# A change to a kernel

A Trainium2 kernel in raw Bass. Each change is traced through the code before it is run; then its result is given, and at the end why.

## The inputs

From the reference program:

~~~python
D_MODEL = 1024
BATCH = 1
SEQ = 512
DEPTH = 2
DEC_BATCH = 8
DEC_SEQ = 1
PAST_LEN = 1024
PAGE_SIZE = 128
HEAD_DIM = 64
ROT_DIM = HEAD_DIM // 4
ROPE_THETA = 500000.0
NSA_HEADS = 8
NSA_GROUPS = 2
NSA_HPG = NSA_HEADS // NSA_GROUPS
CMP_STRIDE = 16
CMP_BLOCK = 2 * CMP_STRIDE
SEL_BLOCK = 64
TOP_N = 16
WINDOW = 512
SB_HEADS = 4
FOX_HEADS = 4
FORGET_BIAS_INIT = 3.0
Q_BLOCK = 128
NSA_W = NSA_HEADS * HEAD_DIM
NSA_KV_W = NSA_GROUPS * HEAD_DIM
SB_W = SB_HEADS * HEAD_DIM
FOX_W = FOX_HEADS * HEAD_DIM
N_IN = NSA_W + 6 * NSA_KV_W + 3 * NSA_HEADS + 3 * SB_W + 3 * FOX_W + FOX_HEADS + 3 * D_MODEL
D_FF = ((8 * D_MODEL + 3 * 256 - 1) // (3 * 256)) * 256
SEL_FORCE_SCORE = 1.0e4
NEG_INF = -1.0e30
RMS_EPS = 1e-6
kernel_name = 'nsa_stickbreak_fox_hybrid_step'
~~~

The reference program's inputs, by name, type and shape:

~~~text
x_prompt: float32 [1, 512, 1024]
x_sample: float32 [8, 1, 1024]
cache_nsa_cmp_kv: float32 [2, 80, 128, 2, 2, 64]
cache_nsa_sel_kv: float32 [2, 80, 128, 2, 2, 64]
cache_sb_kv: float32 [2, 80, 128, 2, 4, 64]
cache_fox_kv: float32 [2, 80, 128, 2, 4, 64]
cache_fox_logf: float32 [2, 80, 128, 4]
state_nsa_win_kv: float32 [2, 8, 512, 2, 2, 64]
page_table: int32 [8, 8]
norm_mix_g: float32 [2, 1024]
norm_ffn_g: float32 [2, 1024]
norm_final_g: float32 [1024]
w_in: float32 [2, 1024, 5916]
b_forget: float32 [2, 4]
cmp_pos: float32 [2, 32, 64]
w_cmp_k: float32 [2, 2048, 64]
w_cmp_v: float32 [2, 2048, 64]
w_up_nsa: float32 [2, 512, 1024]
w_up_sb: float32 [2, 256, 1024]
w_up_fox: float32 [2, 256, 1024]
w_out: float32 [2, 1024, 1024]
w_ffn_gate: float32 [2, 1024, 2816]
w_ffn_up: float32 [2, 1024, 2816]
w_ffn_down: float32 [2, 2816, 1024]
~~~

## The kernel

This version passes the check below. Parts that the changes do not touch are left out, as marked.

~~~python
import concourse.bass as bass
from concourse import mybir
from contextlib import ExitStack
import numpy as np
P = 128
D = 1024
KD = D // P
SEQ, NS = 512, 8
T = SEQ + NS
H2 = T // 2
TT = SEQ // P
DEPTH = 2
PAST, PAGE = 1024, 128
NPG = PAST // PAGE
NPOOL = NS * NPG * 5 // 4
DH = 64
G = 2
STRIDE, CBLK = 16, 32
NCP = SEQ // STRIDE - 1
NCS = PAST // STRIDE - 1
NBLK = PAST // 64
WIN = 512
DFF = 2816
NF = DFF // P
N_IN = 5916
NEG = -1.0e30
EPS = 1e-6
SCALE = DH ** -0.5
CMPK, CMPV, SELK, SELV, WINK, WINV, SBQ, SBK, SBV, FXQ, FXK, FXV = 4, 5, 6, 7, 8, 9, 10, 12, 14, 16, 18, 20
NT = 22
QTILES = (0, 1, 2, 3, SBQ, SBQ + 1, FXQ, FXQ + 1)
ROPE = (0, 1, 2, 3, CMPK, SELK, WINK)
NAT = (CMPK, CMPV, SELK, SELV, WINK, WINV, SBK, SBK + 1, SBV, SBV + 1, FXK, FXK + 1, FXV, FXV + 1)
NATV = (SELV, WINV, SBV, SBV + 1, FXV, FXV + 1)
# ... lines 35 to 41 stand in the diff
    _c += _w
NCONST = _c
NKEEP = CONST["mcausal"][0]
CHUNKS = ([("in", c) for c in range(6)] + [("cmp", 0)]
          + [x for h in range(2) for x in [("up", h)] + [("mg", h, b) for b in range(3)]]
          + [("out", 0), ("out", 1)] + [("ffn", j) for j in range(NF // 2)]
          + [("down", n, h) for n in range(4) for h in range(2)])
RING = 3
NCH = len(CHUNKS)
assert NCH % RING == 0
UNITS = ([("cmp", b, h) for b in range(NS) for h in range(2)] + [("selk", b, 0) for b in range(NS)]
         + [("wink", b, 0) for b in range(NS)]
         + [(k, b, h) for b in range(NS) for h in range(2) for k in ("fxk", "sbk")]
         + [u for b in range(NS) for u in [("selv", b, 0)] + [(k, b, h) for h in range(2) for k in ("fxv", "sbv")] + [("winv", b, 0)]])
NU = len(UNITS)
USLOTS = 6
NKU = UNITS.index(("selv", 0, 0))
KSTEPS = {"cmp": 2, "selk": 2, "wink": 1, "fxk": 2, "sbk": 2}
UT = (4, 5, 6, 7, 8, 9, 12, 13)
ACT_CHAIN, DVE_CHAIN = 12, 85
PAIRS = [("nsa", t) for t in range(4)] + [("fox", 0), ("fox", 1)]
SOFT = [(p, br) for p in range(4) for br in ("cmp", "sel", "win")] + [(4, "fox"), (5, "fox")]
ITEMS = [(u, i) for u in range(len(SOFT)) for i in range(TT)]
TURNS = [(u, j) for u in UNITS[2 * NS:NKU] for j in range(KSTEPS[u[0]])]
# ... lines 66 to 73 left out
def in_order():
    dec = [("sc", 0), ("sc", 1), ("sc", 2)]
    last = {u[0]: n for n, (u, j) in enumerate(TURNS) if u[0][0] != "p"}
    done = {last["selk"]: 0, last["wink"]: 1}
    for n in range(len(TURNS) - 2):
        dec.append(("turn_s", n))
        if n:
# ... lines 81 to 83 left out
            if n - 3 in done:
                dec.append(("weigh_s", done[n - 3]))
    n = len(TURNS) - 2
    dec += [("score_s", n - 1), ("news", 2), ("soft", 2), ("zs", 0)]
    val = [("weigh_s", 2), ("zs", 1), ("turn_s", n), ("zs", 2), ("turn_s", n + 1), ("zs", 3)]
    val += [("value_s", u) for u in range(NKU, NU)]
# ... lines 90 to 115 left out
        self.more = more
def w_dmas(ch):
    return {"cmp": 2, "up": 4, "ffn": 2}.get(ch[0], {("in", 0): 8, ("in", 2): 2}.get(ch, 1))
def u_dmas(u):
    return {"cmp": 4, "selk": 8, "selv": 8, "wink": 1, "winv": 1}.get(u[0], 4)
def layer_counts():
    items = len(ITEMS)
    ksteps = CMPT + len(TURNS)
    c = dict(sq_ready=2 * KD, sq_used=2 * KD, rs_ready=2, h_ready=2 * KD, x_upd=2 * KD,
             proj_ps=NT, proj_ev=NT, rot_ps=len(ROPE), rope_done=len(ROPE), nat_ps=len(NAT), nat_ev=len(NAT),
             new_ps=1, new_ev=1, gate_ps=1, gate_ev=1, gate_sig=1, lf_abs=1, lf_ln=1, lf_done=1, cum_ps=1, cum_ev=1,
             sig_dma=32, lf_in=16 * NS * NPG, out_dma=16 * (2 * len(NAT) + 2), q_ev=1, new_ready=1,
             ck_ps=1, ck_ev=1, cvt_ps=1, cvt_ev=1,
             kt_ps=ksteps, kt_ev=ksteps, cs_ps=8, cs_ev=8, cvs_ps=2, cvs_ev=2, wv_in=32, cmp_zero=2,
             s_ps=items, nm_ready=items, exp_done=items, rr_ready=items, p_scaled=items, pt_ps=2 * items,
             pt_ev_a=items, pt_ev_d=items, pv_done=len(SOFT), o_ev=8,
             sbz_ps=4, sb_ln=4, sb_sp=4, sbc_ps=4, sb_w=4, sb_pv=4,
# ... lines 133 to 139 stand in the diff
    f32, bf16, i32 = mybir.dt.float32, mybir.dt.bfloat16, mybir.dt.int32
    ALU, ACT, AX = mybir.AluOpType, mybir.ActivationFunctionType, mybir.AxisListType
    PER = layer_counts()
    ctx = ExitStack()
    with ctx:
        def sb(name, shape, dt=f32):
            return ctx.enter_context(nc.sbuf_tensor(name, shape, dt))
        xT = sb("xT", [P, KD, T])
        hT = sb("hT", [P, KD, T])
        PT = sb("PT", [P, NT, T])
        ring = sb("ring", [P, RING, 4096])
        ARENA = 6500
        arena = sb("arena", [P, ARENA])
        units = sb("units", [P, USLOTS, 1024])
        vnat = sb("vnat", [P, len(NATV), TT, P])
        cst = sb("cst", [P, NKEEP])
        maskb = sb("maskb", [P, 4 * P], bf16)
# ... lines 157 to 176 left out
        LF = sb("LF", [P, NPG, NS, 4])
# ... lines 178 to 184 left out
        pgt = sb("pgt", [1, NS * NPG], i32)
# ... lines 186 to 189 left out
        ps = ctx.enter_context(nc.psum_tensor("ps", [P, 8, 512], f32))
        def ar(at, *shape):
            n = int(np.prod(shape))
            v = arena[:, at:at + n]
            if len(shape) == 1:
                return v
            names = "abcd"[:len(shape)]
            return v.rearrange(f"p ({' '.join(names)}) -> p {' '.join(names)}", **dict(zip(names, shape)))
        posn = ar(5120, DEPTH, G, DH)[0:CBLK]
        sq, rs, rinv = ar(0, 2, T), ar(2 * T, T), ar(3 * T, T)
        ropet, knat, natS = ar(0, T), ar(T, len(NATV) + 2, TT * P), ar(T + 7 * 512 + 512, len(NAT), P)
        KC = ar(0, 2, 2, PAST)
        cvT = ar(4096, 2, NCS)
        WC = [ring[:, 2 * j, :].rearrange("p (l e) -> p l e", l=CBLK) for j in range(2)]
        PTb = ring[:, 0, :].rearrange("p (a b c) -> p a b c", a=2, b=TT)
        Pb = ring[:, 2, 0:2048].rearrange("p (a b c) -> p a b c", a=2, b=2)
        zt, spb, wb = (ring[:, 0, i * 1280:(i + 1) * 1280] for i in range(3))
# ... lines 207 to 212 stand in the diff
        sg = [vnat[:, :, :, :].rearrange("p a b c -> p (a b c)")[:, i * T:(i + 1) * T] for i in range(2)]
        dg = ar(4372, 3, 64)[0:64]
        DM, pcT, t17 = ar(4564, 160)[0:NS], ar(4724, 64)[0:64], ar(4788, 4, 20)[0:64]
        UP = ar(0, 12, T)
        fs = ar(0, 2, T)
        def C(name, rows=P):
            a, n = CONST[name]
            return cst[0:rows, a:a + n]
        identb, mcausal, mstrict, mcmpb = (maskb[:, i * P:(i + 1) * P] for i in range(4))
        ident, rot = C("ident"), C("rot")
        o0 = CONST["upper"][0]
        cum_fwd = cst[:, o0:o0 + 4 * P]
        o1 = CONST["ones"][0]
        cum_bwd = cst[:, o1:o1 + 8 * P]
        sems = {}
        for name in list(PER) + ["const_in", "const_ok", "xt_ps", "xt_in", "y_ps", "y_ev", "y_dma", "win_dma", "pg_in",
                                 "post_ps", "dve_chain", "act_chain", "init_z"] \
                + [f"w{i}" for i in range(RING)] + [f"u{i}" for i in range(USLOTS)]:
            sems[name] = ctx.enter_context(nc.semaphore(name))
        CREDIT = {"down_ps": PER["down_ps"], "v_used": PER["v_used"]}
# ... lines 233 to 246 left out
        def at(eng, name, l, n):
            assert n >= 1, name
            return count(eng, l, PER[name], n + CREDIT.get(name, 0) + BASE.get(name, 0))
        def apart(eng):
            value = regs[eng.engine]["value"]
            eng.reg_add(value, value, 1)
            eng.reg_mul(value, value, 2)
# ... lines 254 to 268 left out
        for n, u in enumerate(UNITS):
# ... lines 270 to 274 left out
        for n, u in enumerate(UNITS):
            if n < 2 * NS:
                unit_read.append(("kt_ps", 8 * (n // 4) + 4 + n % 4 + 1))
            elif n < NKU:
                unit_read.append(("kt_ps", CMPT + TURN_OF[u, KSTEPS[u[0]] - 1] + 1))
            else:
                unit_read.append(("v_used", n - NKU + 1))
# ... lines 282 to 285 left out
        def unit_in(eng, l, u):
            n = UNITS.index(u)
# ... lines 288 to 295 left out
        def _(sp):
# ... lines 297 to 299 left out
            dma(ar(0, TT, D), A["x_prompt"][0].rearrange("(t p) d -> p t d", p=P)).then_inc(sems["const_in"], 16)
            dma(ar(TT * D, D)[0:NS], A["x_sample"].rearrange("b s d -> (b s) d")).then_inc(sems["const_in"], 16)
# ... lines 302 to 315 left out
            def load_chunk(l, n):
# ... lines 317 to 323 left out
                def put(at, k, cols, src):
                    dma(slot[:, at:at + k * cols].rearrange("p (k n) -> p k n", k=k), src).then_inc(sem, 16)
# ... lines 326 to 334 left out
                elif ch[0] == "in":
                    c0 = (0, 512, 1024, 1304, 1816, 2328)[ch[1]]
                    put(0, KD, 512, w_in[:, :, c0:c0 + 512])
                elif ch[0] == "cmp":
                    compression(l, "w_cmp_k", slot, sem)
                elif ch[0] == "mg":
                    c0 = 2844 + ch[2] * D + ch[1] * 512
                    put(0, KD, 512, w_in[:, :, c0:c0 + 512])
                elif ch[0] == "up":
                    cs = slice(ch[1] * 512, ch[1] * 512 + 512)
# ... lines 345 to 352 left out
                elif ch[0] == "out":
                    put(0, KD, 512, A["w_out"][l].rearrange("(k p) n -> p k n", p=P)[:, :, ch[1] * 512:ch[1] * 512 + 512])
                elif ch[0] == "ffn":
                    for j, w in enumerate(("w_ffn_gate", "w_ffn_up")):
                        put(j * 2048, KD, 256, A[w][l].rearrange("(k p) n -> p k n", p=P)[:, :, ch[1] * 256:ch[1] * 256 + 256])
                else:
                    put(0, NF // 2, 256, A["w_ffn_down"][l].rearrange("(h k p) n -> h p k n", h=2, p=P)[ch[2]][:, :, ch[1] * 256:ch[1] * 256 + 256])
            page_regs = [sp.alloc_register(f"pages{i}") for i in range(NS * NPG // 2)]
            page_reg = sp.alloc_register("page")
            held = set()
            def load_unit(l, n):
                kind, b, h = UNITS[n]
# ... lines 365 to 370 left out
                def pages_known(first, n):
                    for k in range(first // 2, (first + n) // 2):
                        if k not in held:
                            held.add(k)
# ... lines 375 to 378 left out
                def rows(name):
# ... lines 380 to 384 left out
                if kind == "selk":
                    pages_known(b * NPG, NPG)
                    first = page(b * NPG)
                    if b == 0:
                        sp.wait_ge(sems["new_ready"], at(sp, "new_ready", Layer(0), 1))
                    for i in range(b * NPG, (b + 1) * NPG):
                        pg = page(i) if i > b * NPG else first
                        dma(LFP[i:i + 1, :], rows("cache_fox_logf")[bass.ds(l * NPOOL + pg, 1)]).then_inc(sems["lf_in"], 16)
                if kind in ("wink", "winv"):
                    c0 = 0 if kind == "wink" else P
# ... lines 395 to 397 left out
                else:
                    name, c0, cols = {"cmp": ("cache_nsa_cmp_kv", 0, 256), "selk": ("cache_nsa_sel_kv", 0, 128),
                                      "selv": ("cache_nsa_sel_kv", 128, 128), "fxk": ("cache_fox_kv", 0, 256),
                                      "fxv": ("cache_fox_kv", 256, 256), "sbk": ("cache_sb_kv", 0, 256),
                                      "sbv": ("cache_sb_kv", 256, 256)}[kind]
                    k = 1024 // cols
                    pages_known(b * NPG + h * k, k)
                    first = page(b * NPG + h * k)
                    free()
                    for j in range(k):
                        pg = page(b * NPG + h * k + j) if j else first
                        dma(slot[:, j * cols:(j + 1) * cols], rows(name)[l * NPOOL + pg][:, c0:c0 + cols]).then_inc(sem, 16)
            with sp.Fori(0, DEPTH) as l:
# ... lines 411 to 421 left out
                for n in range(USLOTS, NU):
# ... lines 423 to 427 left out
        def _(pe):
            mm = nc.tensor.matmul
            def tp(o, i, n):
                return nc.tensor.transpose(o, i, ident[0:n, 0:n])
            pe.sem_inc(sems["down_ps"], PER["down_ps"])
            pe.sem_inc(sems["v_used"], PER["v_used"])
            pe.wait_ge(sems["const_in"], 16 * 12)
            for k in range(KD):
                if k >= 2:
                    pe.wait_ge(sems["x_upd"], k - 1)
                for t in range(TT):
                    tp(ps[:, 2 * (k % 2), t * P:(t + 1) * P], ar(0, TT, D)[:, t, k * P:(k + 1) * P], P)
                tp(ps[:, 2 * (k % 2) + 1, 0:NS], ar(TT * D, D)[0:NS, k * P:(k + 1) * P], NS).then_inc(sems["xt_ps"], 1)
# ... lines 441 to 443 left out
            def norm(l, w):
                pe.wait_ge(sems["x_upd"], count(pe, l, PER["x_upd"], w * KD + KD - 2))
                for k in range(KD):
                    pe.wait_ge(sems["sq_ready"], at(pe, "sq_ready", l, w * KD + k + 1))
                    mm(ps[:, 0, 0:H2], C("ones")[:, 0:P], sq[:, k % 2, 0:H2], start=k == 0, stop=k == KD - 1)
                    mm(ps[:, 1, 0:H2], C("ones")[:, 0:P], sq[:, k % 2, H2:T], start=k == 0, stop=k == KD - 1).then_inc(sems["sq_used"], 1)
            def tile(b, pairs):
                n = len(pairs)
                for k, (w, a) in enumerate(pairs):
                    mm(ps[:, b, 0:H2], w, a[:, 0:H2], start=k == 0, stop=k == n - 1)
                    last = mm(ps[:, b + 1, 0:H2], w, a[:, H2:T], start=k == 0, stop=k == n - 1)
                return last
            def project(l):
                def post(i):
                    pe.wait_ge(sems["proj_ev"], at(pe, "proj_ev", l, i + 1))
                    if i in ROPE:
# ... lines 460 to 465 left out
                        mm(ps[:, 5, 0:H2], rot, PT[:, i, H2:T], start=True, stop=True).then_inc(sems["rot_ps"], 1)
# ... lines 467 to 477 left out
                for i in range(NT):
# ... lines 479 to 483 left out
                    for k in range(KD):
# ... lines 485 to 487 left out
                        last = mm(ps[:, 2 * (i % 2) + 1, 0:H2], w[:, k, j * P:(j + 1) * P], hT[:, k, H2:T], start=k == 0, stop=k == KD - 1)
                    last.then_inc(sems["proj_ps"], 1)
                    if i == WINV:
# ... lines 491 to 494 left out
                        for k in range(KD):
                            last = mm(ps[0:NS, 4, 264:292], hT[:, k, SEQ:T], w[:, k, 256:284], start=k == 0, stop=k == KD - 1)
# ... lines 497 to 504 left out
                for n, i in enumerate(NAT):
                    last = tp(ps[0:NS, n // 4, n % 4 * P:(n % 4 + 1) * P], PT[:, i, SEQ:T], P)
                last.then_inc(sems["new_ps"], 1)
            def cumulate(l):
                pe.wait_ge(sems["lf_done"], at(pe, "lf_done", l, 1))
                for t in range(TT):
                    last = mm(ps[0:4, 4, t * P:SEQ], lfn[:, t, :], cum_fwd[:, 0:SEQ - t * P], start=t == 0, stop=True, skip_group_check=True)
                last.then_inc(sems["cum_ps"], 1)
            def compress(l):
# ... lines 514 to 550 left out
                for q in range(4):
# ... lines 552 to 560 left out
                    apart(pe)
# ... lines 562 to 566 left out
            def heads(idx):
                kind, t = PAIRS[idx]
                return t if kind == "nsa" else FXQ + t
            def scores(l, n):
# ... lines 571 to 575 left out
                for hh in range(2):
                    r = slice(hh * DH, (hh + 1) * DH)
                    o = ps[:, hh, :]
                    q = PT[r, qt, i * P:(i + 1) * P]
                    if br == "cmp":
                        mm(o[:, 0:NCP], q, ckP[r, 0, 0:NCP], start=True, stop=True, skip_group_check=True)
                        last = mm(o[:, 0:NCP], identb, mcmpb[:, i * 32:i * 32 + NCP], start=False, stop=True, skip_group_check=True)
                        continue
                    kt = {"sel": SELK, "win": WINK}.get(br) or FXK + idx - 4
                    w = (i + 1) * P
                    mm(o[:, 0:w], q, PT[r, kt, 0:w], start=True, stop=True, skip_group_check=True)
                    if br == "fox":
                        h = 2 * (idx - 4) + hh
                        mm(o[:, 0:w], C("onehot", 4)[:, h * P:(h + 1) * P], ncum[:, 0:w], start=False, stop=True, skip_group_check=True)
                    last = mm(o[:, i * P:w], identb, mcausal, start=False, stop=True, skip_group_check=True)
# ... lines 591 to 605 left out
            def values(l, u):
# ... lines 607 to 612 left out
                for hh in range(2):
                    r = slice(hh * DH, (hh + 1) * DH)
                    o = ps[r, 3, :]
                    if br == "cmp":
                        last = mm(o, cvP[0:NCP, r], PTb[0:NCP, hh, 0, :], start=True, stop=True, skip_group_check=True)
                        continue
                    v = {"sel": 0, "win": 1}.get(br)
                    v = idx if v is None else v
                    for j in range(TT):
                        last = mm(o[:, j * P:SEQ], vnat[:, v, j, r], PTb[:, hh, j, j * P:SEQ], start=br == "fox" and j == 0,
                                  stop=True, skip_group_check=True)
# ... lines 624 to 626 left out
            def stick(l, hd):
                f, hh = hd // 2, hd % 2
                r = slice(hh * DH, (hh + 1) * DH)
# ... lines 630 to 634 left out
                for j in (0, 1, 3, 2):
                    w = SEQ - j * P
                    mm(zp[:, ZO[j]:ZO[j] + w], PT[r, SBK + f, j * P:(j + 1) * P], PT[r, SBQ + f, j * P:SEQ], start=j != 3, stop=True, skip_group_check=True)
                    last = mm(zp[:, ZO[j]:ZO[j] + P], identb, mstrict, start=False, stop=True, skip_group_check=True)
                last.then_inc(sems["sbz_ps"], 1)
            def behind(l, hd):
                pe.wait_ge(sems["sb_sp"], at(pe, "sb_sp", l, hd + 1))
                for j in range(TT):
                    w = SEQ - j * P
                    last = mm(zp[:, ZO[j]:ZO[j] + w], C("nupper"), spb[:, ZO[j]:ZO[j] + w], start=False, stop=True, skip_group_check=True)
                    for i in range(j + 1, TT):
                        w = SEQ - i * P
                        o = ZO[j] + (i - j) * P
                        last = mm(zp[:, o:o + w], C("nones"), spb[:, ZO[i]:ZO[i] + w], start=False, stop=True, skip_group_check=True)
                last.then_inc(sems["sbc_ps"], 1)
            def stick_v(l, hd):
                f, hh = hd // 2, hd % 2
                r = slice(hh * DH, (hh + 1) * DH)
# ... lines 653 to 655 left out
                for j in range(TT):
                    w = SEQ - j * P
                    last = mm(ps[r, 3, j * P:SEQ], vnat[:, 2 + f, j, r], wb[:, ZO[j]:ZO[j] + w], start=j == 0, stop=True, skip_group_check=True)
                last.then_inc(sems["sb_pv"], 1)
            def sc(l, part):
                if part == 0:
# ... lines 662 to 664 left out
                elif part == 1:
                    pe.wait_ge(sems["sc_p"], at(pe, "sc_p", l, 1))
                    apart(pe)
                    mm(ps[0:64, 5, 128:128 + 64], C("group", 64), pc[:, :], start=True, stop=True).then_inc(sems["pg_ps"], 1)
            def turn_s(l, n):
# ... lines 670 to 680 left out
                bank = ps[:, 4, :]
                if u[0][0] == "p" or u[0] == "lf":
                    apart(pe)
                if u[0] == "lf":
                    for h in range(4):
                        last = tp(bank[:, h * 64:(h + 1) * 64], LFP[:, h:512:4], 64)
                elif u[0] == "p_cmp":
                    last = tp(ps[0:NCS, 4, 0:64], pc[:, 0:NCS], 64)
                elif u[0] == "p_sel":
                    for i in range(NPG):
                        last = tp(bank[:, i * 64:(i + 1) * 64], SS[0:64, i * P:(i + 1) * P], 64)
                elif u[0] == "p_win":
                    for i in range(4):
                        last = tp(bank[:, i * 64:(i + 1) * 64], SW[0:64, i * P:(i + 1) * P], 64)
                elif u[0] == "p_fox":
                    for i in range(NPG):
                        last = tp(bank[:, i * 32:(i + 1) * 32], SF[0:32, i * P:(i + 1) * P], 32)
                elif u[0] == "p_new":
                    mm(ps[0:NS, 4, 0:64], C("row8", 64), dg[:, 0, :], start=True, stop=True)
                    mm(ps[0:NS, 4, 64:128], C("row8", 64), dg[:, 1, :], start=True, stop=True)
                    last = mm(ps[0:NS, 4, 128:160], C("row4", 32), dg[0:32, 2, 0:32], start=True, stop=True)
                else:
                    v = s.rearrange("p (j c) -> p j c", c={"selk": 128, "wink": 128}.get(u[0], 256))
                    for i in range(4):
                        if u[0] in ("selk", "wink"):
                            last = tp(bank[:, i * P:(i + 1) * P], v[:, 4 * j + i, :], P)
                        else:
                            last = tp(bank[:, i * P:(i + 1) * P], v[:, i, j * P:(j + 1) * P], P)
                last.then_inc(sems["kt_ps"], 1)
            def score_s(l, n):
# ... lines 711 to 713 left out
                kind, b, h = u
                pe.wait_ge(sems["kt_ev"], at(pe, "kt_ev", l, CMPT + n + 1))
                kt = KT[:, SCORE_OF[n] % 2, :]
                if kind == "selk":
                    last = mm(ps[0:64, 6 + j, :], qn[:, b, :], kt, start=b == 0, stop=b == NS - 1)
                elif kind == "wink":
# ... lines 720 to 722 left out
                else:
                    if b == 0 and h == 0 and j == 0 and kind == "fxk":
                        pe.wait_ge(sems["s_ev"], at(pe, "s_ev", l, 2))
                    q, r = (qf, slice(0, 32)) if kind == "fxk" else (qs, slice(32, 64))
                    last = mm(ps[r, 6 + h, :], q[:, j, b, :], kt, start=b == 0 and j == 0, stop=True, skip_group_check=True)
                last.then_inc(sems["smm"], 1)
            def news(l, c):
# ... lines 730 to 733 left out
                if c == 2:
                    for j in range(NPG):
                        for h in range(2):
                            w = min((j + 1) * P - h * 512, 512)
                            if w > 0:
                                a = (7 - j) * P + h * 512
                                mm(ps[0:32, 6 + h, 0:w], LF[:, j, :, :].rearrange("p b h -> p (b h)"), cum_bwd[:, a:a + w],
                                   start=False, stop=True, skip_group_check=True)
# ... lines 742 to 749 left out
            def zs(l, part):
                if part == 1:
                    pe.wait_ge(sems["s_ev"], at(pe, "s_ev", l, 4))
                    apart(pe)
                    for j in range(NPG):
                        last = nc.tensor.transpose(ps[:, 7, j * 32:(j + 1) * 32], ZS[:, j * P:(j + 1) * P], ident[64:96, 64:96])
                    last.then_inc(sems["zt_ps"], 1)
                elif part == 2:
                    pe.wait_ge(sems["z_sp"], at(pe, "z_sp", l, 1))
                    mm(ps[:, 5, 0:256], C("nupper"), zsp[:, :], start=True, stop=True, skip_group_check=True)
                    for k in range(1, NPG):
                        last = mm(ps[:, 5, 0:(NPG - k) * 32], C("nones"), zsp[:, k * 32:256], start=False, stop=True, skip_group_check=True)
                    last.then_inc(sems["zc_ps"], 1)
            def value_s(l, n):
                kind, b, h = UNITS[n]
                sk = dict(stop=True, skip_group_check=True)
                if n == NKU:
                    pe.wait_ge(sems["kt_ev"], at(pe, "kt_ev", l, CMPT + len(TURNS)))
                    pe.wait_ge(sems["z_w"], at(pe, "z_w", l, 1))
                    mm(ps[:, 6, 0:64], vnew[:, 0, :], DM[:, 0:64], start=True, **sk)
                    mm(ps[:, 6, 0:64], vnew[:, 1, :], DM[:, 64:128], start=False, **sk)
                    for c in range(NS):
                        mm(ps[:, 6, c * 8:(c + 1) * 8], cvS[:, c, :], pcT[0:NCS, c * 8:(c + 1) * 8], start=False, **sk)
                    for f in range(2):
# ... lines 774 to 791 stand in the diff
                pe.wait_ge(sems["cvt_ev"], at(pe, "cvt_ev", l, 1))
                pe.wait_ge(sems["cvs_ev"], at(pe, "cvs_ev", l, 2))
                pe.wait_ge(sems["q_ev"], at(pe, "q_ev", l, 1))
                for part in PLAN:
# ... lines 796 to 801 stand in the diff
                pe.wait_ge(sems["o_ev"], at(pe, "o_ev", l, 8))
                n = 0
                for hf in range(2):
                    w = weights_in(pe, l, ("up", hf))
                    for br in range(3):
                        k0 = (0, 4, 6)[br]
                        for c in range(4):
                            if n >= 4:
                                pe.wait_ge(sems["mt_ev"], at(pe, "mt_ev", l, n - 3))
                            tile(2 * (n % 4), [(w[:, (k0 + k) * 512 + c * P:(k0 + k) * 512 + (c + 1) * P], PT[:, t, :]) for k, t in enumerate(OT[br])]
                                 ).then_inc(sems["mt_ps"], 1)
                            n += 1
                    for br in range(3):
                        w = weights_in(pe, l, ("mg", hf, br)).rearrange("p (k n) -> p k n", k=KD)
                        for c in range(4):
                            pe.wait_ge(sems["mt_ev"], at(pe, "mt_ev", l, n - 3))
                            tile(2 * (n % 4), [(w[:, k, c * P:(c + 1) * P], hT[:, k, :]) for k in range(KD)]).then_inc(sems["mt_ps"], 1)
                            n += 1
# ... lines 820 to 830 left out
            def ffn(l):
                for i in range(NF):
                    w = weights_in(pe, l, ("ffn", i // 2)).rearrange("p (j k n) -> p j k n", j=2, k=KD)
                    c = slice((i % 2) * P, (i % 2 + 1) * P)
# ... lines 835 to 864 left out
            for k in range(KD):
# ... lines 866 to 870 left out
                tp(ps[0:NS, 5 + 2 * (k % 2), 0:P], hT[:, k, SEQ:T], P).then_inc(sems["y_ps"], 1)
        @block.scalar
        def _(act):
# ... lines 874 to 884 left out
            def project(l):
                rows = lambda a: a.rearrange("p (t c) -> p t c", t=TT)
# ... lines 887 to 889 left out
                def store(n):
                    t = NAT[n]
                    act.wait_ge(sems["nat_ev"], at(act, "nat_ev", l, n + 1))
                    src = vnat[:, NATV.index(t), :, :] if t in NATV else rows(knat[:, NATK.index(t), :])
# ... lines 894 to 986 left out
            def sc(l, part):
                if part == 0:
                    act.wait_ge(sems["sc_nm"], at(act, "sc_nm", l, 1))
                    fn(pc[:, 0:NCS], ps[0:64, 5, 64:64 + NCS], ACT.Exp, bias=s1[:, 0:1], accum_out=s1[:, 1:2]).then_inc(sems["sc_exp"], 1)
            def soft(l, i):
                S, rows = ((SS, 64), (SW, 64), (SF, 32))[i]
                act.wait_ge(sems["s_nm"], at(act, "s_nm", l, i + 1))
                fn(S[0:rows], S[0:rows], ACT.Exp, bias=s1[0:rows, 4 + 4 * i:5 + 4 * i], accum_out=s1[0:rows, 5 + 4 * i:6 + 4 * i]).then_inc(sems["s_exp"], 1)
            def zs(l, part):
                if part == 1:
# ... lines 997 to 1000 left out
                elif part == 3:
                    act.wait_ge(sems["z_sum"], at(act, "z_sum", l, 1))
                    fn(zw[:, :, :].rearrange("p j c -> p (j c)"), za, ACT.Exp).then_inc(sems["z_w"], 1)
            def attend(l):
                for part in PLAN:
                    {"scores": scores, "turn": turn, "values": values, "stick": stick, "behind": behind, "stick_v": stick_v,
                     "sc": sc, "soft": soft, "zs": zs}.get(part[0], lambda *_: None)(l, *part[1:])
# ... lines 1008 to 1044 left out
        def _(pool):
            with pool.Fori(0, DEPTH) as i0:
                l = in_layers(pool, i0)
                for j, c in enumerate((3, 5)):
                    pool.wait_ge(sems[chunk_read[c][0]], at(pool, chunk_read[c][0], l, chunk_read[c][1]))
                    apart(pool)
                    nc.gpsimd.memset(WC[j][0:DH, :, DH:P], 0.0)
                    nc.gpsimd.memset(WC[j][DH:P, :, 0:DH], 0.0).then_inc(sems["cmp_zero"], 1)
                for n, (u, i) in enumerate(ITEMS):
# ... lines 1054 to 1057 left out
                    apart(pool)
                    for hh in range(2):
                        p, one = Pb[:, b, hh, 0:w], rr[:, b, hh:hh + 1]
                        if br == "fox":
                            last = nc.gpsimd.tensor_scalar(p, p, one, None, ALU.mult)
                        else:
                            c = (idx + 4 * hh) * 3 + ("cmp", "sel", "win").index(br)
                            last = nc.gpsimd.tensor_scalar(p, p, one, gnat[:, i, c:c + 1], ALU.mult, ALU.mult)
                    last.then_inc(sems["p_scaled"], 1)
        @block.vector
        def _(dve):
# ... lines 1069 to 1074 left out
            def own(ins, name, l, n):
                ins.then_inc(sems[name], 1)
                dve.wait_ge(sems[name], at(dve, name, l, n))
            dve.wait_ge(sems["const_in"], 16 * 12)
            v.memset(epsb[:, :], EPS)
            v.tensor_copy(identb, ident)
# ... lines 1081 to 1086 left out
            for k in range(KD):
                dve.wait_ge(sems["xt_ps"], k + 1)
                v.tensor_copy(xT[:, k, 0:SEQ], ps[:, 2 * (k % 2), :])
                v.tensor_copy(xT[:, k, SEQ:T], ps[:, 2 * (k % 2) + 1, 0:NS]).then_inc(sems["x_upd"], 1)
# ... lines 1091 to 1093 left out
            def norm(l, w, g):
# ... lines 1095 to 1098 left out
                for k in range(KD):
                    v.scalar_tensor_tensor(hT[:, k, :], xT[:, k, :], g(k), rinv, ALU.mult, ALU.mult).then_inc(sems["h_ready"], 1)
            def project(l):
                def rope(i):
# ... lines 1103 to 1105 left out
                    v.tensor_tensor(half(ropet), pair(4), half(C("sin")), ALU.mult)
                    link(v.tensor_tensor(PT[:, i, :], PT[:, i, :], C("cos"), ALU.mult))
                    v.tensor_tensor(PT[:, i, :], PT[:, i, :], ropet, ALU.add).then_inc(sems["rope_done"], 1)
# ... lines 1109 to 1113 left out
                for i in range(NT + 2):
                    if i == WINK:
# ... lines 1116 to 1119 left out
                        v.tensor_tensor(lfn[:, :, :], gnat[:, :, 24:28], b.rearrange("p (a h) -> p a h", a=1).broadcast_to([P, TT, 4]), ALU.add)
                        v.tensor_tensor(lfs[:, :], gsmp[:, 24:28], b[0:NS, :], ALU.add).then_inc(sems["gate_ev"], 1)
# ... lines 1122 to 1137 left out
                for g in range(G):
                    r = slice(g * DH, (g + 1) * DH)
                    dst = qn[r, :, :].rearrange("p b c -> p (b c)")
                    for t in range(4):
                        v.tensor_copy(dst[:, g * 4 + t:g * 4 + t + 72 * 7 + 1:72], PT[r, t, SEQ:T])
                    for f in range(2):
                        c = 2 * f + g
                        v.tensor_copy(qs[r, f, :, :].rearrange("p b c -> p (b c)")[:, c:c + 36 * 7 + 1:36], PT[r, SBQ + f, SEQ:T])
                        last = v.tensor_copy(qf[r, f, :, :].rearrange("p b c -> p (b c)")[:, c:c + 36 * 7 + 1:36], PT[r, FXQ + f, SEQ:T])
                last.then_inc(sems["q_ev"], 1)
                dve.wait_ge(sems["cum_ps"], at(dve, "cum_ps", l, 1))
                v.tensor_scalar(ncum[:, :], ps[0:4, 4, :], -1.0, None, ALU.mult).then_inc(sems["cum_ev"], 1)
            def compress(l):
                dve.wait_ge(sems["ck_ps"], at(dve, "ck_ps", l, 1))
                link(v.tensor_copy(cbias[:, :], ps[:, 2:4, 64]))
                for j in range(2):
                    last = v.tensor_scalar(ckP[:, j, 0:NCP], ps[:, 2 + j, 0:NCP], cbias[:, j:j + 1], None, ALU.add)
# ... lines 1155 to 1163 left out
                def compressed(q, kv):
                    dve.wait_ge(sems["cs_ps"], at(dve, "cs_ps", l, 2 * q + kv + 1))
                    to = cvT[:, :, :] if kv else ckT[:, 2 * q:2 * q + 2, :]
                    v.tensor_scalar(to.rearrange("p b n -> p (b n)"), ps[:, 4 + kv, 0:2 * NCS], cbias[:, kv:kv + 1], None, ALU.add
# ... lines 1168 to 1185 left out
            def weigh(l, n):
# ... lines 1187 to 1189 left out
                if SOFT[u][1] == "cmp":
                    m = CONST["cmp01"][0] + i * 32
                    link(v.tensor_tensor(Pb[:, b, :, 0:NCP], Pb[:, b, :, 0:NCP],
                                         cst[:, m:m + NCP].rearrange("p (a c) -> p a c", a=1).broadcast_to([P, 2, NCP]), ALU.mult))
# ... lines 1194 to 1209 left out
            def stick(l, hd):
# ... lines 1211 to 1213 left out
                v.scalar_tensor_tensor(spb, zp, 0.0, zt, ALU.max, ALU.add).then_inc(sems["sb_sp"], 1)
            nb = NBLK
            def sc(l, part):
                if part == 0:
                    dve.wait_ge(sems["sc_ps"], at(dve, "sc_ps", l, 1))
                    v.tensor_reduce(s1[:, 0:1], ps[0:64, 5, 64:64 + NCS], AX.X, ALU.max, negate=True).then_inc(sems["sc_nm"], 1)
                elif part == 1:
# ... lines 1221 to 1223 left out
                    v.tensor_scalar(pc[:, 0:NCS], pc[:, 0:NCS], s1[:, 2:3], None, ALU.mult).then_inc(sems["sc_p"], 1)
                else:
                    dve.wait_ge(sems["pg_ps"], at(dve, "pg_ps", l, 1))
                    link(v.tensor_copy(pgb[:, 1:65], ps[0:64, 5, 128:192]))
                    link(v.tensor_tensor(dg[:, 0, :], pgb[:, 0:64], pgb[:, 1:65], ALU.add))
# ... lines 1229 to 1232 left out
                    link(v.tensor_tensor(t17[:, 1, 1:nb - 1], t17[:, 1, 1:nb - 1], C("blk", 64), ALU.mult))
                    link(v.tensor_reduce(s1[:, 3:4], t17[:, 1, 1:nb - 1], AX.X, ALU.max))
                    link(v.memset(t17[:, 2, 0:nb], 0.0))
                    link(v.tensor_scalar(t17[:, 2, 1:nb - 1], C("blk", 64), s1[:, 3:4], NEG, ALU.is_equal, ALU.mult))
                    own(v.tensor_scalar(pc[:, 0:NCS], pc[:, 0:NCS], g64[:, 0:1], None, ALU.mult), "drop", l, 1)
            def turn_s(l, n):
                u, j = TURNS[n]
                dve.wait_ge(sems["kt_ps"], at(dve, "kt_ps", l, CMPT + n + 1))
                bank = ps[:, 4, :]
                if u[0] == "lf":
                    for hh in range(4):
                        last = v.tensor_copy(LF[:, :, :, hh], bank[:, hh * 64:(hh + 1) * 64].rearrange("p (b j) -> p j b", b=NS))
# ... lines 1245 to 1247 left out
                elif u[0] == "p_sel":
                    v.tensor_copy(PTs[:, :, :].rearrange("p j c -> p (j c)"), bank).then_inc(sems["kt_ev"], 1)
                elif u[0] == "p_win":
                    v.tensor_copy(PTw[:, :, :].rearrange("p j c -> p (j c)"), bank[:, 0:256]).then_inc(sems["kt_ev"], 1)
                elif u[0] == "p_fox":
                    v.tensor_copy(PTf[:, :, :].rearrange("p j c -> p (j c)"), bank[:, 0:256]).then_inc(sems["kt_ev"], 1)
                elif u[0] == "p_new":
                    v.tensor_copy(DM[:, :], ps[0:NS, 4, 0:160]).then_inc(sems["kt_ev"], 1)
                else:
# ... lines 1257 to 1259 left out
                    v.tensor_copy(KT[:, m % 2, :], bank).then_inc(sems["kt_ev"], 1)
            SOFTS = ((SS, 64, 1024), (SW, 64, 512), (SF, 32, 1024))
            def soft(l, i):
                S, rows, n = SOFTS[i]
                dve.wait_ge(sems["snew"], at(dve, "snew", l, i + 1))
                v.tensor_copy(S[0:rows, n:n + 1], ps[0:rows, 5, i:i + 1])
                if i == 0:
                    own(v.tensor_tensor(SS[0:64, 0:1024].rearrange("p (b c) -> p b c", c=64),
                                        ps[0:64, 6:8, :].rearrange("p a (b c) -> p (a b) c", c=64),
                                        t17[:, 2, 0:nb].rearrange("p (b a) -> p b a", a=1).broadcast_to([64, nb, 64]), ALU.add), "s_ev", l, 1)
                elif i == 1:
                    own(v.tensor_copy(SW[0:64, 0:512], ps[0:64, 6, :]), "s_ev", l, 2)
                else:
                    own(v.tensor_scalar(SF[0:32, 0:1024], ps[0:32, 6:8, :].rearrange("p a c -> p (a c)"), l32[:, 0:1], None, ALU.add), "s_ev", l, 3)
                c = 4 + 4 * i
                v.tensor_reduce(s1[0:rows, c:c + 1], S[0:rows], AX.X, ALU.max, negate=True).then_inc(sems["s_nm"], 1)
            def weigh_s(l, i):
                S, rows, n = SOFTS[i]
                c = 4 + 4 * i
                dve.wait_ge(sems["s_exp"], at(dve, "s_exp", l, i + 1))
                link(v.reciprocal(s1[0:rows, c + 2:c + 3], s1[0:rows, c + 1:c + 2]))
                if i < 2:
                    link(v.tensor_tensor(s1[0:rows, c + 2:c + 3], s1[0:rows, c + 2:c + 3], g64[:, i + 1:i + 2], ALU.mult))
                own(v.tensor_scalar(S[0:rows], S[0:rows], s1[0:rows, c + 2:c + 3], None, ALU.mult), "s_p", l, i + 1)
                v.tensor_scalar(dg[0:rows, i, 0:rows], ident[0:rows, 0:rows], S[0:rows, n:n + 1], None, ALU.mult).then_inc(sems["dg"], 1)
            def zs(l, part):
                if part == 0:
                    v.tensor_copy(ZS, ps[32:64, 6:8, :].rearrange("p a c -> p (a c)")).then_inc(sems["s_ev"], 1)
                elif part == 2:
                    dve.wait_ge(sems["z_abs"], at(dve, "z_abs", l, 1))
                    own(v.scalar_tensor_tensor(zsp, ps[:, 7, 0:256], 0.0, za, ALU.max, ALU.add), "z_sp", l, 1)
                elif part == 3:
# ... lines 1292 to 1303 stand in the diff
                        v.tensor_copy(PT[r, t, SEQ:T], ps[r, 6, g * 4 + t:g * 4 + t + 57:8])
                    for f in range(2):
                        v.tensor_copy(PT[r, FXQ + f, SEQ:T], ps[r, 6, 64 + f * 16 + g:64 + f * 16 + g + 15:2])
                        last = v.tensor_copy(PT[r, SBQ + f, SEQ:T], ps[r, 6, 96 + f * 16 + g:96 + f * 16 + g + 15:2])
                last.then_inc(sems["so_ev"], 1)
            def merge(l):
                for k in range(24):
                    hf, br, c = k // 12, k % 12 // 4, k % 4
                    dve.wait_ge(sems["mt_ev"], at(dve, "mt_ev", l, 24 * hf + 12 + k % 12 + 1))
                    u = PT[:, UT[4 * hf + c], :]
                    if br == 0:
                        v.tensor_tensor(u, sg[k % 2], UP[:, 4 * br + c, :], ALU.mult).then_inc(sems["mul"], 1)
                        continue
                    own(v.tensor_tensor(UP[:, 4 * br + c, :], sg[k % 2], UP[:, 4 * br + c, :], ALU.mult), "mul", l, k + 1)
                    if br == 1:
                        link(v.tensor_tensor(u, u, UP[:, 4 * br + c, :], ALU.add))
                    else:
                        v.tensor_tensor(u, u, UP[:, 4 * br + c, :], ALU.add).then_inc(sems["u_ready"], 1)
                for n in range(8):
                    dve.wait_ge(sems["mt_ps"], at(dve, "mt_ps", l, 48 + n + 1))
                    v.tensor_tensor(half(xT[:, n, :]), half(xT[:, n, :]), pair(2 * (n % 4)), ALU.add).then_inc(sems["x_upd"], 1)
            def ffn(l):
                for i in range(NF):
                    dve.wait_ge(sems["ffn_s"], at(dve, "ffn_s", l, i + 1))
                    dve.wait_ge(sems["ffn_u"], at(dve, "ffn_u", l, i + 1))
                    v.tensor_tensor(half(PT[:, i, :]), half(fs[:, i % 2, :]), pair(4 + 2 * (i % 2)), ALU.mult).then_inc(sems["hid"], 1)
                for n in range(4):
                    dve.wait_ge(sems["down_ps"], at(dve, "down_ps", l, 2 * n + 2))
                    for c in range(2):
                        v.tensor_tensor(half(xT[:, 2 * n + c, :]), half(xT[:, 2 * n + c, :]), pair(4 * (n % 2) + 2 * c), ALU.add).then_inc(sems["x_upd"], 1)
# ... lines 1334 to 1355 left out
def constants():
    t = np.zeros((P, NCONST), np.float32)
    def put(name, a):
        c, n = CONST[name]
        t[0:a.shape[0], c:c + n] = a.reshape(a.shape[0], n)
    i, j = np.arange(P)[:, None], np.arange(P)[None, :]
    put("ident", np.eye(P))
    rot = np.zeros((P, P))
    for h in range(P // DH):
        for d in range(8):
            rot[h * DH + d + 8, h * DH + d] = -1.0
            rot[h * DH + d, h * DH + d + 8] = 1.0
    put("rot", rot)
    put("upper", (i <= j).astype(np.float32))
    put("ones", np.ones((P, 7 * P)))
    put("later", (i > j).astype(np.float32))
    put("nupper", -(i >= j).astype(np.float32))
    put("nones", -np.ones((P, P)))
    inv = (np.float32(500000.0) ** (-np.arange(8, dtype=np.float32) / np.float32(8))).astype(np.float32)
    pos = np.concatenate([np.arange(SEQ), np.full(NS, PAST)]).astype(np.float32)
    ang = (pos[None, :] * inv[:, None]).astype(np.float32)
    cos, sin = np.ones((P, T), np.float32), np.zeros((P, T), np.float32)
    for h in range(P // DH):
        for o in (0, 8):
            cos[h * DH + o:h * DH + o + 8], sin[h * DH + o:h * DH + o + 8] = np.cos(ang), np.sin(ang)
    put("cos", cos)
    put("sin", sin)
    r, c = np.arange(64)[:, None], np.arange(64)[None, :]
# ... lines 1384 to 1389 stand in the diff
    sees = (np.arange(32)[None, None, :] * STRIDE + CBLK - 1 <= tok) & (np.arange(32) < NCP)
    put("cmp01", sees.astype(np.float32))
    put("mcausal", np.where(j > i, NEG, 0.0))
    put("mstrict", np.where(i >= j, NEG, 0.0))
    put("mcmp", np.where(sees, 0.0, NEG))
    return t
_INS = ["x_prompt", "x_sample", "cache_nsa_cmp_kv", "cache_nsa_sel_kv", "cache_sb_kv", "cache_fox_kv", "cache_fox_logf",
        "state_nsa_win_kv", "page_table", "norm_mix_g", "norm_ffn_g", "norm_final_g", "w_in", "b_forget", "cmp_pos",
        "w_cmp_k", "w_cmp_v", "w_up_nsa", "w_up_sb", "w_up_fox", "w_out", "w_ffn_gate", "w_ffn_up", "w_ffn_down"]
_OUTS = [("y_prompt", (1, SEQ, D)), ("y_sample", (NS, 1, D)),
         ("p_cmp", (DEPTH, 1, SEQ, 2, G, DH)), ("p_sel", (DEPTH, 1, SEQ, 2, G, DH)), ("p_sb", (DEPTH, 1, SEQ, 2, 4, DH)),
         ("p_fox", (DEPTH, 1, SEQ, 2, 4, DH)), ("p_logf", (DEPTH, 1, SEQ, 4)), ("p_win", (DEPTH, 1, WIN, 2, G, DH)),
         ("s_cmp", (DEPTH, NS, 1, 2, G, DH)), ("s_sel", (DEPTH, NS, 1, 2, G, DH)), ("s_sb", (DEPTH, NS, 1, 2, 4, DH)),
         ("s_fox", (DEPTH, NS, 1, 2, 4, DH)), ("s_logf", (DEPTH, NS, 1, 4)), ("s_win", (DEPTH, NS, WIN, 2, G, DH))]
def kernel(**inputs):
    import concourse.bacc as bacc
    from concourse.bass_utils import run_bass_kernel_spmd
    nc = bacc.Bacc("TRN2", target_bir_lowering=False, num_devices=1, dynamic_dma_scratch_size=1024)
    arrays = {f"in_{n}": np.ascontiguousarray(inputs[n]) for n in _INS}
    arrays["in_consts"] = constants()
    args = {n[3:]: nc.dram_tensor(n, a.shape, mybir.dt.from_np(a.dtype), kind="ExternalInput").ap() for n, a in arrays.items()}
    outs = {n: nc.dram_tensor(f"out_{n}", s, mybir.dt.float32, kind="ExternalOutput").ap() for n, s in _OUTS}
    build(nc, args, outs)
    r = run_bass_kernel_spmd(nc, [arrays], core_ids=[0])
    return tuple(r.results[0][f"out_{n}"] for n, _ in _OUTS)
~~~

## The check

Each version is built for the chip and then run in the instruction-level simulator with its race detector on. The run must end, and the outputs must be finite and agree with the reference within bounds. A version can fail by a data race, a semaphore race, a deadlock, NaN or inf, wrong values, a read of memory that it has not written, or a refusal by the build. The simulator fills memory that was never written with NaN and refuses most reads of bytes that still belong to an earlier tile.

## Change 1, to the kernel above

~~~diff
--- before.py
+++ after.py
@@ -35,7 +35,7 @@
 NATK = tuple(t for t in NAT if t not in NATV)
 CONST, _c = {}, 0
 for _n, _w in (("ident", P), ("rot", P), ("upper", P), ("ones", 7 * P), ("later", P), ("nupper", P),
-               ("nones", P), ("cos", T), ("sin", T), ("group", 64), ("row8", 8), ("row4", 8),
+               ("nones", P), ("cos", T), ("sin", T), ("group", 64), ("row8", 8), ("row4", 8), ("mine", 8),
                ("blk", NBLK - 2), ("onehot", 4 * P), ("cmp01", TT * 32),
                ("mcausal", P), ("mstrict", P), ("mcmp", TT * 32)):
     CONST[_n] = (_c, _w)
@@ -133,7 +133,7 @@
              smm=sum(KSTEPS[u[0]] for u in UNITS[:NKU] if u[0] in ("selk", "wink", "fxk", "sbk")),
              sc_ps=1, sc_nm=1, sc_exp=1, sc_p=1, pg_ps=1, drop=1, snew=3, s_ev=4, s_nm=3, s_exp=3, s_p=3,
              zt_ps=1, z_abs=1, z_sp=1, zc_ps=1, z_w=1, z_sum=1, dg=3,
-             v_used=NU - NKU, so_ev=1,
+             v_used=NU - NKU, acc_up=NS, so_ps=1, so_ev=1,
              mt_ps=56, mt_ev=48, mul=24, u_ready=8, ffn_g=NF, ffn_s=NF, ffn_u=NF, hid=NF, down_ps=8)
     return c
 def build(nc, A, out):
@@ -207,6 +207,7 @@
         SS, PTs, SW, PTw = ar(0, 1025), ar(1028, NPG, 64), ar(1544, 513), ar(2060, 4, 64)
         SF, PTf = ar(2320, 1025), ar(3348, NPG, 32)
         za, zsp, zw = ar(3604, 256), ar(3860, 256), ar(4116, NPG, 32)
+        acc = ar(0, 256)
         ZS = arena[64:96, 0:1024]
         LFP = ar(4880, 512)[0:NS * NPG]
         KT = ar(5396, 2, 512)
@@ -774,18 +775,19 @@
                         mm(ps[:, 6, 64 + f * 16:64 + (f + 1) * 16], vnew[:, 4 + f, :],
                            DM[:, 128:160].rearrange("a (b h) -> a b h", h=4)[:, :, 2 * f:2 * f + 2], start=False, **sk)
                 s = unit_in(pe, l, UNITS[n])
+                bank = ps[:, 4 + 3 * (b % 2), :]
+                if kind == "selv" and b >= 2:
+                    pe.wait_ge(sems["acc_up"], at(pe, "acc_up", l, b - 1))
                 if kind in ("selv", "winv"):
                     s = s.rearrange("p (j c) -> p j c", j=8)
-                    for j in range(8 if kind == "selv" else 4):
-                        p = PTs if kind == "selv" else PTw
-                        last = mm(ps[:, 6, b * 8:(b + 1) * 8], s[:, j, :], p[:, j, b * 8:(b + 1) * 8], start=False, **sk)
+                    p, n_t = (PTs, NPG) if kind == "selv" else (PTw, 4)
+                    for j in range(n_t):
+                        last = mm(bank[0:64, 0:P], p[:, j, :], s[:, j, :], start=kind == "selv" and j == 0, **sk)
                 else:
                     s = s.rearrange("p (j c) -> p j c", j=4)
-                    p, o = (PTf, 64) if kind == "fxv" else (zw, 96)
+                    p, rows = (PTf, slice(64, 96)) if kind == "fxv" else (zw, slice(96, 128))
                     for j in range(4):
-                        for f in range(2):
-                            last = mm(ps[:, 6, o + f * 16 + b * 2:o + f * 16 + b * 2 + 2], s[:, j, f * P:(f + 1) * P],
-                                      p[:, 4 * h + j, b * 4 + 2 * f:b * 4 + 2 * f + 2], start=False, **sk)
+                        last = mm(bank[rows, 0:256], p[:, 4 * h + j, :], s[:, j, :], start=h == 0 and j == 0, **sk)
                 last.then_inc(sems["v_used"], 1)
             def attend(l):
                 pe.wait_ge(sems["cum_ev"], at(pe, "cum_ev", l, 1))
@@ -796,6 +798,15 @@
                     {"scores": scores, "turn": turn, "values": values, "stick": stick, "behind": behind, "stick_v": stick_v,
                      "sc": sc, "turn_s": turn_s, "score_s": score_s, "news": news, "zs": zs, "value_s": value_s}.get(
                         part[0], lambda *_: None)(l, *part[1:])
+                pe.wait_ge(sems["acc_up"], at(pe, "acc_up", l, NS))
+                apart(pe)
+                sk = dict(start=False, stop=True, skip_group_check=True)
+                mm(ps[:, 6, 0:64], acc[0:64, 0:P], ident[0:64, 0:64], **sk)
+                for p, o in ((64, 64), (96, 96)):
+                    one = ident[p:p + 32, p:p + 32].rearrange("a (b h) -> a b h", h=4)
+                    for f in range(2):
+                        last = mm(ps[:, 6, o + f * 16:o + (f + 1) * 16], acc[p:p + 32, f * P:(f + 1) * P], one[:, :, 2 * f:2 * f + 2], **sk)
+                last.then_inc(sems["so_ps"], 1)
             OT = [[0, 1, 2, 3], [SBQ, SBQ + 1], [FXQ, FXQ + 1]]
             def merge(l):
                 pe.wait_ge(sems["so_ev"], at(pe, "so_ev", l, 1))
@@ -1292,12 +1303,24 @@
                     dve.wait_ge(sems["zc_ps"], at(dve, "zc_ps", l, 1))
                     link(v.tensor_copy(za, ps[:, 5, 0:256]))
                     v.tensor_tensor(za, za, ps[:, 7, 0:256], ALU.add).then_inc(sems["z_sum"], 1)
+            def value_s(l, n):
+                kind, b, h = UNITS[n]
+                if kind != "winv":
+                    return
+                dve.wait_ge(sems["v_used"], at(dve, "v_used", l, n - NKU + 1))
+                for rows, w in ((slice(0, 64), P), (slice(64, 128), 256)):
+                    o, mine = ps[rows, 4 + 3 * (b % 2), 0:w], C("mine")[rows, b:b + 1]
+                    if b == 0:
+                        last = v.tensor_scalar(acc[rows, 0:w], o, mine, None, ALU.mult)
+                    else:
+                        last = v.scalar_tensor_tensor(acc[rows, 0:w], o, mine, acc[rows, 0:w], ALU.mult, ALU.add)
+                own(last, "acc_up", l, b + 1)
             def attend(l):
                 dve.wait_ge(sems["sig_dma"], at(dve, "sig_dma", l, 32))
                 for part in PLAN:
                     {"scores": scores, "weigh": weigh, "turn": turn, "stick": stick, "sc": sc, "turn_s": turn_s, "soft": soft,
-                     "weigh_s": weigh_s, "zs": zs}.get(part[0], lambda *_: None)(l, *part[1:])
-                dve.wait_ge(sems["v_used"], at(dve, "v_used", l, NU - NKU))
+                     "weigh_s": weigh_s, "zs": zs, "value_s": value_s}.get(part[0], lambda *_: None)(l, *part[1:])
+                dve.wait_ge(sems["so_ps"], at(dve, "so_ps", l, 1))
                 for g in range(G):
                     r = slice(g * DH, (g + 1) * DH)
                     for t in range(4):
@@ -1384,6 +1407,8 @@
     put("group", (r // 4 == c // 4).astype(np.float32))
     put("row8", (r // 8 == np.arange(8)[None, :]).astype(np.float32))
     put("row4", (np.arange(32)[:, None] // 4 == np.arange(8)[None, :]).astype(np.float32))
+    q = np.arange(P)[:, None]
+    put("mine", (np.where(q < 64, q // 8, q % 32 // 4) == np.arange(8)[None, :]).astype(np.float32))
     put("blk", np.tile(np.arange(1, NBLK - 1), (64, 1)).astype(np.float32))
     put("onehot", np.repeat(np.eye(4), P, axis=1))
     tok = np.arange(TT)[None, :, None] * P + np.arange(P)[:, None, None]
~~~

### Trace

1. The diff, in order.
 - CONST gains `("mine", 8)` before `mcausal`, so `NKEEP` grows by 8 floats.
 - PER gains `acc_up=NS` (8) and `so_ps=1`.
 - `acc = ar(0, 256)` covers arena columns 0:256 on all 128 partitions.
 - PE `value_s` writes bank 4 or 7 instead of bank 6, using p as stationary and s as moving.
 - PE `attend` gains a tail: wait `acc_up`, five matmuls into bank 6, increment `so_ps`.
 - DVE gains `value_s`, folding the bank into `acc`, and its final wait moves from `v_used` to `so_ps`.
 - `constants()` fills "mine".

2. Constant block. Offsets are recomputed from `_w`. `ones` and `later` remain adjacent, so `cum_bwd` is unchanged. "mine" lies before "mcausal" and therefore inside `cst[P, NKEEP]`. Its `put` writes 128x8. Row q<64 gives q//8, and rows 64:128 give q%32//4, which matches `b * 8` and `b * 4` column groups.

3. Space. `cst` grows 32 bytes per partition. Several SBUF tensors are left out, so the total cannot be formed, and the growth is small. `acc` reuses the arena.

4. Shapes, first trip b=0. Bank is 4.
 - selv: `s` is [128, 8, 128] and `PTs[:, j, :]` is [128, 64], so the output is 64x128, matching `bank[0:64, 0:P]`. Eight matmuls run, with the flag at j=0.
 - fxv h=0: `PTf[:, j, :]` is [128, 32] and `s[:, j, :]` is [128, 256]. The output is rows 64:96, 256 columns.
 - sbv h=0: the same shape in rows 96:128 with `zw`.
 - h=1 uses page indices 4..7 with start False.
 - winv: four matmuls add to rows 0:64 with start False.

5. Do the start flags clear a neighbour's partial sum? On trn2 the Trainium skill's PSUM page has `first_mm` clear one bank across only the 32-partition quadrants written. selv clears quadrants 0 and 1, fxv quadrant 2, sbv quadrant 3. Each group owns whole quadrants, and `h == 0 and j == 0` fires once per group. No sum is lost.

6. Is bank 4 or 7 still in use when b=0 or b=1 begins?
 - Bank 4 was the `turn_s` bank. At n == NKU, PE waits `kt_ev` to CMPT + len(TURNS), the last evacuation.
 - Bank 7 held the `zt` transposes, read by DVE in `v.tensor_tensor(za, za, ps[:, 7, 0:256], ...)`, which increments `z_sum`. ACT waits `z_sum` before incrementing `z_w`, and PE waits `z_w` at n == NKU.
 - The prefill parts of `PLAN` use banks 0, 1 and 3 in the printed lines. The transpose bank and `zp` are left out, but decode already occupied 4 to 7 beside them.

7. Reuse of the two banks. For b=2, bank 4 again, selv waits `acc_up` at 1, reached after DVE folds b=0. For b=5, bank 7, it waits for 4, meaning b=3 is folded. For b=7 it waits for 6, meaning b=5. DVE reads only after the winv `v_used` of that b. For b=0 that is n-NKU+1 = 6, and for b=7 it is 48 = NU-NKU. Matmuls complete in program order, so the winv increment covers the earlier groups. DVE on bank 4 meets PE on bank 7, hence no bank collision.

8. Is `acc` initialised, and does it overwrite live data? At b=0 both row halves are written by `tensor_scalar` without reading `acc`. Columns 0:256 of rows 64:128 and 0:128 of rows 0:64 are covered; the tail reads exactly these. `acc` overlies SS and ZS. SS is read by the `p_sel` transposes and ZS by the `zs` part 1 transposes, both earlier on PE than winv b=0, whose `v_used` DVE awaits. DVE's own `S` writes were closed by `own(..., "s_p", ...)`. PTs starts at 1028, PTw at 2060, PTf at 3348, zw at 4116, so none overlaps. KC was consumed by compression.

9. DVE read after write on `acc`. At b=1 `scalar_tensor_tensor` reads `acc` written at b=0. Same-engine order would not be sufficient, but `own(last, "acc_up", l, b + 1)` waits for completion. The first half has no increment; it precedes `last` in the strict-FIFO queue, and the next trip's first half follows the wait and a whole intervening op. Operands: one PSUM input, one SBUF input and a [64, 1] scalar, all starting in the same quadrant. Legal.

10. Is garbage multiplied by zero? Rows of other sequences hold their finite weights times b's values, and "mine" zeroes them. The old p columns and V bytes are the same inputs, all finite.

11. The tail. The first matmul takes `acc[0:64, 0:P]` with a 64x64 identity, giving 128x64 with column b*8+h. For p=64, `one` is [32, 8, 4] cut to two heads and the output is 16 columns at 64+f*16. For p=96, the output is at 96+f*16. These are the layout read by `so_ev`. Start False must add to the new-token terms. Bank 6 was opened with `start=True` at NKU and nothing flagged enters it afterwards, so the bits set there remain. The sb column range 96:128 is read as before.

12. Matmuls at partition 96. Output `bank[96:128]` and operands `acc[96:128]`, `ident[96:128, 96:128]` are new starts. The Trainium skill's TensorE page allows tile positions 0/32/64/96, with operand starts agreeing; K=32 and M=32 fit there. Whether the builder derives position 96 unaided is not shown.

13. Row tiles in the tail. The p=64 and p=96 matmuls have K=32 in different row tiles and both write bank 6, back to back with no wait. The PSUM page warns that two TensorE writes from different row tiles of one mode into one bank and quadrant collide. Columns are disjoint, which does not help on the chip. Does the printed check see it? Two writes on one engine have queue order and matmuls complete in order, so a detector of unordered accesses finds an order. It remains the main doubt; nothing printed shows row tiles being modelled.

14. Cycle of waits? PE at selv b waits on DVE's part for winv b-2, earlier in the same PLAN. DVE waits on PE at the same part. The tail waits `acc_up` 8, incremented within the DVE loop, before DVE waits `so_ps`. No cycle forms. In layer 1 `at` scales by PER for the new names, and both have exactly 8 and 1 increments per layer.

15. Reuse after the tail. `UP = ar(0, 12, T)` overlies `acc`. PE merge waits `so_ev`, which follows `so_ps`, so `acc` has been read before UP can be filled from merge banks. Banks 4 and 7 were folded by `acc_up` 8.

16. Weighing. No certain fault appears. The riskiest new access is the overwriting of SS and ZS by `acc`, closed by DVE's `v_used` wait. Residual risks are the row-tile writes of step 13 and the start at 96. The forecast is a pass.

Verdict before the run: it passes the check (chance of passing: 66 in 100).

### Result

The version failed with a data race.

~~~text
PsumBankConflict: PSUM bank conflict (core 0): PE WRITE(ps) and the earlier PE WRITE(ps) both use PSUM bank 6, partitions 0-31, and nothing orders them: the earlier instruction is PE instruction #2483 and engine PE is only synchronized with PE instructions through #2480. PSUM collision: two Tensor Engine matmuls from different row tiles (stationary operands at SBUF partitions 64 and 96, tiling mode 32x128) write the same PSUM bank quadrant (partitions 0-127 and 0-127) without ordering. The PE array runs different row tiles of one tiling mode concurrently; on trn2 this is NRT error 1004 (PSUM_COLLISION) at 4 or more fp32 columns per matmul and silently wrong sums at 1-2 columns.
Prior Instruction I-11461 :  PE Matmult out=[dt.float32@ps_set+3152:[[4096, 128], [1, 16]]] in=[dt.float32@cst_set+220610:[[3446, 32], [4, 8], [1, 2]], dt.float32@arena_set+416128:[[6500, 32], [1, 128]]] start_tensor_calc=False stop_tensor_calc=True tile_size=(32, 128) tile_position=(64, 0) 
Current Instruction I-11462 :  PE Matmult out=[dt.float32@ps_set+3168:[[4096, 128], [1, 16]]] in=[dt.float32@cst_set+330912:[[3446, 32], [4, 8], [1, 2]], dt.float32@arena_set+624000:[[6500, 32], [1, 128]]] start_tensor_calc=False stop_tensor_calc=True tile_size=(32, 128) tile_position=(96, 0) 
~~~

## Trying a fix

Step 13 found this. The message names its pair: stationary operands at partitions 64 and 96, mode 32x128, bank 6, I-11461 and I-11462 writing 16 columns each. Contracting all 128 partitions of `acc`, with the zeros of `ident` dropping foreign rows, leaves no row tiles to order.

~~~diff
--- before.py
+++ after.py
@@ -802,9 +802,9 @@
                 apart(pe)
                 sk = dict(start=False, stop=True, skip_group_check=True)
-                mm(ps[:, 6, 0:64], acc[0:64, 0:P], ident[0:64, 0:64], **sk)
+                mm(ps[:, 6, 0:64], acc[:, 0:P], ident[:, 0:64], **sk)
                 for p, o in ((64, 64), (96, 96)):
-                    one = ident[p:p + 32, p:p + 32].rearrange("a (b h) -> a b h", h=4)
+                    one = ident[:, p:p + 32].rearrange("a (b h) -> a b h", h=4)
                     for f in range(2):
-                        last = mm(ps[:, 6, o + f * 16:o + (f + 1) * 16], acc[p:p + 32, f * P:(f + 1) * P], one[:, :, 2 * f:2 * f + 2], **sk)
+                        last = mm(ps[:, 6, o + f * 16:o + (f + 1) * 16], acc[:, f * P:(f + 1) * P], one[:, :, 2 * f:2 * f + 2], **sk)
                 last.then_inc(sems["so_ps"], 1)
             OT = [[0, 1, 2, 3], [SBQ, SBQ + 1], [FXQ, FXQ + 1]]
~~~

All five tail matmuls now use the full 128 rows, so none occupies a different row tile. The new read is `acc[0:64, 128:256]`, which the fold does not write: it holds finite weighed `SS` values, written earlier by DVE before its `acc_up` increments, and `ident` multiplies them by zero. No count or space changes. The remaining risk is a fault in the second layer or in left-out lines that the early stop hid. Chance of passing: 85 in 100.

The patched version passed the check.

The patch cures the fault: the tail's writes to bank 6 no longer come from separate row tiles, and the run completes both layers; the patched version was not run on a chip. No wait was added and no part of the change is given up. The f=1 matmuls now rely on the leftover `SS` values in `acc[0:64, 128:256]` being finite, which the pass supports for these inputs. No other printed place needs mending.

## Why change 1 failed

The deciding rule is in the Trainium skill's PSUM page: different row tiles of one tiling mode may not write one bank and quadrant at the same time, and software has to order them. On a chip the harm is real: that page measured error 1004 at 4 or more fp32 columns per matmul.

Before the change the unit matmuls in `value_s` contracted `s[:, j, ...]` over all 128 partitions, so their writes to bank 6 formed no separate row tiles.

The trace in hindsight. Step 13 is where the forecast went wrong. It named the exact pair and the chip's collision rule, then let it go with "a detector of unordered accesses finds an order" and "nothing printed shows row tiles being modelled". That closed the step on an absence. It also used in-order completion as an order between writes, although the PSUM page makes row tiles the exception.

The printed operands were enough to decide it: `acc[p:p + 32, ...]` starts at 64, then 96, the output is in `ps[:, 6, ...]` both times, and no wait separates the loop's trips. Step 16 reduced this to a residual risk and ranked the arena overlap of step 8 above it.

Step 12's doubt about position 96 is settled for the operands by `tile_position=(96, 0)` in the message, and for the output `bank[96:128]` by the pass of the patched version, which keeps that write. The first tail matmul of the failing version, with 64 partitions, is in a different mode. The message does not flag it, and whether it can collide with the 32-partition ones is not settled here. The counts in step 7 hold, among them 6 value units per sequence and 48 in all.

To carry over. When a change makes matmuls contract over partition slices that start at different row groups, check whether two of them from different row tiles of one tiling mode write the same PSUM bank and quadrant with no wait to order them; neither queue order nor disjoint columns makes that safe.
